# A change to a kernel

A Trainium2 kernel in raw Bass. Each change is traced through the code before it is run; then its result is given, and at the end why.

## The inputs

From the reference program:

~~~python
D_MODEL = 1024
BATCH = 1
SEQ = 512
DEPTH = 1
CHUNK = 64
N_MEM = 256
HEAD_DIM = 64
D_MIX = D_MODEL
FOX_HEADS = D_MIX // 2 // HEAD_DIM
CHK_HEADS = D_MIX // 2 // HEAD_DIM
D_FOX = FOX_HEADS * HEAD_DIM
D_CHK = CHK_HEADS * HEAD_DIM
LEFT_CHUNKS = 8
BAND = (LEFT_CHUNKS + 1) * CHUNK
MAX_REL = 128
N_REL = 2 * MAX_REL + 1
Q_BLOCK = 128
MEM_HEADS = 4
MEM_HEAD_DIM = D_MODEL // MEM_HEADS
D_FF = 4 * D_MODEL
EPS = 1e-6
D_IN = 3 * D_FOX + FOX_HEADS + 3 * D_CHK
DEPTH_2 = 2
N_MIXERS = 2
CONV_WIDTH = 31
HGRN_HEADS = 8
HGRN_DK = D_MODEL // HGRN_HEADS
HGRN_DV = D_MODEL // HGRN_HEADS
FORGET_DIM = HGRN_HEADS * HGRN_DK
D_FF_2 = 4 * D_MODEL
N_CONV_LAYERS = (DEPTH_2 + 1) // 2
N_HGRN_LAYERS = DEPTH_2 // 2
_drawn_inputs = setup_inputs
def setup_inputs(seed=0):
    out = dict(first_inputs(seed))
    for name, value in second_inputs(seed + 1).items():
        if name != "x":
            out[name + "_2"] = value
    return out
def setup_inputs(seed=0):
    import zlib
    import numpy as np
    out = dict(_drawn_inputs(seed))
    spreads = {}
    factors = {'norm1_g_2': 6.932,
     'norm2_g_2': 3.176,
     'ada_b_2': 4.649,
     'conv_dw_b_2': 25.792,
     'conv_ln_g_2': 8.0,
     'conv_ln_b_2': 45.76,
     'hgrn_lb_logits_2': 8.0,
     'hgrn_gn_g_2': 8.0}
    for name, (base, spread) in spreads.items():
        noise = np.random.default_rng([zlib.crc32(name.encode()), seed]).standard_normal(out[name].shape)
        drawn = base * np.exp(spread * noise) if base else spread * noise
        out[name] = __import__('jax').numpy.asarray(drawn.astype(out[name].dtype))
    for name, factor in factors.items():
        out[name] = (out[name] * factor).astype(out[name].dtype)
    return out
~~~

## The kernel

This version passes the check below. Parts that the changes do not touch are left out, as marked.

~~~python
import itertools
from contextlib import ExitStack
import numpy as np
import concourse.bass as bass
from concourse import mybir
F = mybir.dt.float32
FR = mybir.dt.float32r
U32 = mybir.dt.uint32
ALU = mybir.AluOpType
ACT = mybir.ActivationFunctionType
AX = mybir.AxisListType
ADD, MUL, SUB, MAX, MIN = ALU.add, ALU.mult, ALU.subtract, ALU.max, ALU.min
T = 512
KB = 8
# ... lines 15 to 29 left out
for _name, _w in [("mix_pre", 8), ("bf", 1), ("eps", 1), ("mix_out", 8), ("mix_post", 8), ("mem_kv", 8), ("mem_pre", 8), ("mem_post", 8),
                  ("ff_pre", 8), ("ff_post", 8), ("n1", 16), ("n2", 16), ("ada_b", 96), ("dw", 8 * TAPS),
# ... lines 32 to 40 left out
    def up(self, *key, by=1):
        self.value += by
        self.of[key] = self.value
        return self.sem, by
    def at(self, *key):
        return self.sem, self.of[key] if self.counted else 0
# ... lines 47 to 49 left out
    def wait_ge(self, sem, value):
        if self.e is not None and self.met.get(id(sem), 0) < value:
            self.met[id(sem)] = value
            self.e.wait_ge(sem, value)
# ... lines 54 to 56 left out
    def wait_ge(self, sem, value):
        return self
# ... lines 59 to 63 left out
    def put(self, i, *events):
        self.free.append((i, events))
# ... lines 66 to 127 left out
class Schedule:
# ... lines 129 to 131 left out
        self.lin, self.obk, self.tmps = Slots(6), Slots(2), Slots(NTMP)
# ... lines 133 to 137 left out
    def do(self, kind, **kw):
        kw["kind"] = kind
        self.items.append(kw)
# ... lines 141 to 222 left out
    def seam(self, tag, name, k0, c0, src, ev, norm):
        n = self.take(name, k0, c0 + 128 * (KB - 2), 256)
        scale = norm["scale"](0)
        for half in range(2):
            for m in range(2):
# ... lines 228 to 230 left out
                for k in range(0, KB, 2):
                    self.do("lin", nc=256, src=src, half=half, split=False, parts=[p], ks=(k, k + 1))
                    yield 0.25
                    if half and m == 0 and k == 2:
                        norm["close"](0)
# ... lines 236 to 242 left out
                self.lin.put(b, *((*e, *cols(half)[1]) for e in ev(tag, j, b, half)))
                if half and m == 0:
                    next(scale)
                    next(scale)
        run(scale)
    def fresh_tm(self, tag, name, k0, c0, src, ev, between):
        n = self.take(name, k0, c0, 256, ahead=False)
        parts = []
        for i in range(4):
            b, after = self.lin.get()
            parts.append(dict(i=i, b=b, after=after, key=("lin", tag, i)))
        self.do("lin_tm", n=n, src=src, parts=parts[:2], ks=range(3), half=0)
        between()
        self.highs(n + NSPLIT)
        self.do("lin_tm", n=n, src=src, parts=parts[:2], ks=range(3, KB), half=0)
        self.do("lin_tm", n=n, src=src, parts=parts[2:], ks=range(KB), half=1)
        self.piece_done[n] = parts[-1]["key"]
        for p in parts:
            self.lin.put(p["b"], *ev(tag, p["i"], 0, p["b"], p["key"]))
    def linear_tm(self, tag, name, k0, c0, ncols, src, ev, width=T, keep=False):
        for c in range(0, ncols, 256):
            n = self.take(name, k0, c0 + c, 256, keep=keep)
            for i in range(width // 128):
                b, after = self.lin.get()
                parts = [dict(i=i, b=b, after=after, key=("lin", tag, c, i))]
                self.do("lin_tm", n=n, src=src, parts=parts, ks=range(4))
                yield 1.0
                if i == 1:
                    self.lows(1 if keep else 99)
                self.do("lin_tm", n=n, src=src, parts=parts, ks=range(4, KB))
                if i == width // 128 - 1:
                    self.piece_done[n] = parts[0]["key"]
                self.lin.put(b, *ev(tag, i, c, b, parts[0]["key"]))
                yield 1.0
    def square(self, tag, j, blk, after, last=False, by="pool", half=None):
        if last:
            s, free = self.tmps.get() if half != 1 else (self.tail[0], ())
            self.tail = (s, ("act", "sq", tag, j))
            self.do("square", tag=tag, j=j, blk=blk, s=s, after=after, free=free, add=None, half=half)
            return
        if self.nsq == 0:
            self.do("square", tag=tag, j=j, blk=blk, s=None, after=after, free=self.acc, add=None, half=None)
            self.acc = (("act", "sq", tag, j),)
        else:
            s, free = self.tmps.get() if half != 1 else (self.part[0], ())
            self.do("square", tag=tag, j=j, blk=blk, s=s, after=after, free=free, add=self.acc, by=by, half=half)
            self.to_add = dict(tag=tag, j=j, s=s, add=self.acc)
            if half == 0:
                self.part = (s, ((by, "acc", tag, j, 0),))
                return
            self.tmps.put(s, (by, "acc", tag, j))
            self.acc = ((by, "acc", tag, j),)
        self.nsq += 1
    def close(self, tag, size, busy=0, out=None):
        b, after = self.lin.get()
        total, tail, key = self.acc, self.tail, ("mm", "sum", tag)
        self.tail = None
        if tail is not None:
# ... lines 301 to 307 stand in the diff
            self.do("busy", tag=tag, n=busy, b=b, after=after)
            self.lin.put(b, ("mm", "busy", tag))
            self.acc = (("mm", "busy", tag),)
    def close_half(self, tag, size, half, out=None):
        b, after = self.lin.get()
        key, tail = ("mm", "sum", tag), self.tail
        self.do("close", tag=tag, size=size, b=b, after=after, total=self.acc if half else self.part[1], tail=tail, key=key,
                rstd_free=() if half else self.rstd_free, out=out, half=half)
        self.lin.put(b, ("act", "ln", tag) if half else ("act", "ln", tag, 0))
        if half:
            self.tail = None
            self.tmps.put(tail[0], key)
            self.acc, self.nsq = (key,), 0
    def softmax(self, us, add):
        for u in us:
            u["c"] = 4 * (self.ncol % 16)
            self.ncol += 1
        self.do("soft_max", us=us, add=add)
        yield
        self.do("soft_exp", us=us, add=add)
        yield
        self.do("soft_div", us=us, add=add)
    def pair(self, g, p, rows):
        blk, id_ = 4 * g + p, (g, p, rows[-1])
        if rows[0] == 0:
            self.ob[g, p] = self.obk.get()
        o, ofree = self.ob[g, p]
        heads = [[dict(g=g, h=2 * p + x, i=i, w=128 * (i + 1), c0=128 * (i * (i + 1) - rows[0] * (rows[0] + 1)) // 2,
                       pb=64 * x, id=(g, 2 * p + x, i), pid=id_, sc=self.chead[g, 2 * p + x]) for i in rows]
                 for x in range(2)]
        us = [u for both in zip(*heads) for u in both]
        wait = []
        for units in heads:
            b, free = self.lin.get()
            wait += free
            for u in units:
                u["b"] = b
        self.do("scores", us=us, blk=blk, id=id_, after=wait)
        for units in heads:
            slot, free = self.lslots.get()
            for u in units:
                u["l"], u["lfree"] = slot, free
                self.do("bias", u=u)
        yield
        steps = self.softmax(us, True)
        next(steps)
        for units in heads:
            self.lin.put(units[0]["b"], ("dve", "max", units[-1]["id"]))
        yield
        yield from steps
        yield
        for units in heads:
            b, free = self.lin.get()
            for u in units:
                u["b2"] = b
                self.do("turn", u=u, after=free if u is units[0] else ())
            self.lslots.put(units[0]["l"], ("mm", "turn", units[-1]["id"]))
        yield
        for x, units in enumerate(heads):
            slot, free = self.pslots.get()
            for u in units:
                u["p"] = slot
            self.do("turned", u=units[-1], pfree=free, w=sum(u["w"] for u in units))
            self.lin.put(units[0]["b2"], ("act" if x else "dve", "turned", units[-1]["id"]))
        yield
        self.do("values", us=us, g=g, o=o, id=id_, last=[units[-1] for units in heads], ofree=ofree if rows[0] == 0 else ())
        for units in heads:
            self.pslots.put(units[0]["p"], ("mm", "out", id_))
        if rows[-1] == 3:
            self.do("heads", blk=blk, o=o, id=id_)
# ... lines 378 to 383 stand in the diff
            self.chead[0, h] = 2 * (p % 2) + h % 2
            self.do("decay", h=h, sc=self.chead[0, h], n=p // 2 + 1,
                    cfree=(("pool", "bias", (0, h - 4, 3)),) if p > 1 else ())
    def rels(self, p):
        for h in (2 * p, 2 * p + 1):
            self.chead[1, h] = h % 2
            self.do("rel", h=h, sc=h % 2, after=(("dve", "max", (1, h - 2, 3)) if p else ("pool", "bias", (0, h + 4, 3)),))
    def pairs(self):
        self.do("rows")
        self.tmps.put(self.gate_slots[0], ("rows",))
        self.decays(0)
        for g in range(2):
            for p in range(4):
                if g == 0 and p < 3:
                    self.decays(p + 1)
                elif g == 0:
                    self.rels(0)
                else:
                    if p:
                        self.rels(p)
                    for h in (2 * p, 2 * p + 1):
                        self.do("rel_mask", h=h, sc=h % 2)
                for rows in ((0, 1), (2,), (3,)):
                    yield self.pair(g, p, rows)
    def post_pre(self, tag, nxt, src):
        self.close(tag, 1024, busy=BUSY)
        add = {}
        for j in range(KB):
            self.do("post", tag=tag, src=src, j=j, rb=None, z=None)
            if j:
                self.do("pre_lo", tag=tag, nxt=nxt, j=j - 1)
            self.do("post_x", tag=tag, src=src, j=j, pool=False, z=None)
            self.do("pre_hi", tag=tag, nxt=nxt, j=j)
            if j < 4:
                self.to_add = None
                self.square(nxt, j, ("xT", j), (self.x_event(tag, j),), by="dve")
                add[j + 2], self.to_add = self.to_add, None
            if add.get(j) is not None:
                self.do("add_square", **add[j])
        self.do("pre_lo", tag=tag, nxt=nxt, j=KB - 1)
        def rest():
            for j in range(4, KB):
                self.square(nxt, j, ("xT", j), (self.x_event(tag, j),))
        self.beside = rest
        self.rstd_free = (("dve", "post", tag, KB - 1),)
    def x_event(self, tag, j):
        pool = tag == "ff_post" and j in BY_POOL
        return ("pool" if pool else "dve", "x", tag, j)
    def join_part(self, j):
        for kind, key in (("cross", ("dve", "cross")), ("gsq", ("act", "gsq"))):
            s, free = self.tmps.get() if j else (None, ())
            self.do(kind, j=j, s=s, free=free)
            if j == KB - 1:
                self.tails[kind] = s
            elif j:
                self.tmps.put(s, ("dve" if kind == "cross" else "pool", kind + "_sum", j))
    def join(self):
# ... lines 441 to 445 left out
        self.lin.put(by, ("act", "ln", "ff_post"))
# ... lines 447 to 449 left out
        b, after = self.lin.get()
# ... lines 451 to 462 left out
        for j in range(KB):
            s, free = self.tmps.get()
            self.do("mod", tag="c1", j=j, s=s, half=None, after=(*free, self.x_event("ff_post", j)))
# ... lines 466 to 469 left out
            if j == 2:
                self.tmps.put(w, ("act", "ln", "c1"))
        self.lin.put(rb, ("dve", "post", "ff_post", KB - 1))
        self.rstd_free = (("dve", "mod", "c1", KB - 1),)
    def scale(self, tag, before, half):
        end = (0,) if half == 0 else ()
        held = None
        for j in range(KB):
            s, free = self.tmps.get()
            self.do("mod", tag=tag, j=j, s=s, half=half,
                    after=(*free, (*self.x_event(before, j), *(end if j >= KB - 2 else ()))))
# ... lines 481 to 489 left out
    def half_norm(self, tag, before):
# ... lines 491 to 493 left out
        return dict(close=lambda half: self.close_half(tag, 1024, half), scale=lambda half: self.scale(tag, before, half),
                    second=second)
    def ffn(self, tag, w1, r1, w2, r2, src, scaled, ev2, between=None, norm=None):
# ... lines 497 to 507 left out
        for q in range(4):
            yield from self.linear((tag, 1, q), w1, r1, 1024 * q, 1024, src, to_hidden(q),
                                   before=(lambda: self.close(tag, 1024)) if scaled and q == 0 else None,
# ... lines 511 to 515 left out
    def to_x(self, tag, gate, before, last, part=0):
        def ev(t, j, b, half=None):
            key = ("dve", "x", tag if last else (tag, part), j)
            self.do("resid", tag=tag, part=part, lin=t, gate=gate, j=j, b=b, half=half, key=key,
                    after=(self.x_event(before, j) if part == 0 else ("dve", "x", (tag, part - 1), j),))
# ... lines 521 to 524 left out
    def build(self):
        do = self.do
# ... lines 527 to 542 left out
        b, after = self.lin.get()
# ... lines 544 to 563 left out
        def close_first():
# ... lines 565 to 567 left out
            self.close("mix", 1024)
# ... lines 569 to 633 left out
        for j in range(KB):
            if j == 2:
                self.close("chk", 512)
# ... lines 637 to 660 left out
        queries = (self.linear("mq", "w_mq", 0, 0, 1024, ("h", "mem_pre"), to_mq,
                        before=lambda: self.close("mem_pre", 1024), fresh=4, hold=5))
# ... lines 663 to 691 left out
        outward = self.linear("w_mo", "w_mo", 0, 0, 1024, ("h", "mo"), to_block("mem_post"), fresh=2, step=1)
# ... lines 693 to 698 left out
        self.post_pre("mem_post", "ff_pre", "ymix")
# ... lines 700 to 733 left out
        run(weave(self.ffn("ff_pre", "w_ff1", 0, "w_ff2", 0, ("h", "ff_pre"), True, to_y), ada(CHUNKS[0]), RM, start=-12.0))
# ... lines 735 to 880 left out
        self.tmps.put(s2, ("act", "ln", "ln"))
        b, after = self.lin.get()
# ... lines 883 to 1035 left out
        for h in range(KB - 1):
            size = 12 + (8 if h in values_at else 4 * len(gates_at[h])) - (lead if h == 0 else 0)
            alongside(scan(h), self.paced(beside_scan(h)) if h else first, [size / sum(pace) * p for p in pace])
# ... lines 1039 to 1087 left out
        run(self.ffn("mlp2", "mlp1", 1024, "mlp2", 4096, ("h", "m2"), False, to_last, between=m2["second"],
                     norm=dict(close=close_final, scale=scale_final)))
        close_final(1)
        run(scale_final(1))
def build_program(nc, a):
    plan = Schedule()
    with ExitStack() as ctx:
# ... lines 1095 to 1111 left out
        s_mm = Flag(sem("s_psum_ready"))
        s_whi, s_wlo, s_wlo_pool = (Flag(sem(f"s_weight_{n}")) for n in ("high", "low", "low_by_pool"))
        s_hi, s_lo = Flag(sem("s_block_high")), Flag(sem("s_block_low"))
        s_act, s_dve, s_pool = Flag(sem("s_act_tile")), Flag(sem("s_dve_tile")), Flag(sem("s_pool_tile"))
# ... lines 1116 to 1132 left out
        banks = [ctx.enter_context(nc.psum_tensor(f"bank{i}", [128, T], F)) for i in range(8)]
# ... lines 1134 to 1144 left out
        with ExitStack() as st:
            st.enter_context(nc.sbuf_tensor("keep", [128, 26, T], F))
            mP = sb(st, "mP", [128, 2, 2, T])
        with ExitStack() as st:
# ... lines 1149 to 1152 left out
            xsq = sb(st, "xsq", [128, T])
# ... lines 1154 to 1189 left out
        def by_pool(n):
            name, k0, c0, nc_ = plan.pieces[n]
# ... lines 1192 to 1196 left out
        def piece(n):
            name, k0, c0, nc_ = plan.pieces[n]
# ... lines 1199 to 1205 left out
        def first_half(x):
            name, k0, c0, nc_ = plan.pieces[0]
# ... lines 1208 to 1210 left out
        GAIN = {"mem_pre": "mem_pre", "ff_pre": "ff_pre", "mix_post": "mix_post", "mem_post": "mem_post",
# ... lines 1212 to 1217 left out
        def copied(blk):
            return LANDED * sum(16 if direct(i) else 4 for i in range(blk % 2, blk + 1, 2))
# ... lines 1220 to 1228 left out
        def event(ev):
            if ev[0] == "x":
                return s_x[ev[1]], LANDED
            if ev[0] == "rows":
                return s_rows, LANDED
            return flags[ev[0]].at(*ev[1:])
# ... lines 1235 to 1249 left out
        def half(h, g, plane, c0, ln):
            return view(hX, 2048 * (h % 2) + 512 * plane + c0, [[2 * g, ln // (2 * g)], [g + 512, 2], [1, g]])
        def tensor_program(pe):
            mm = pe.e.matmul
            for it in plan.items:
                kind = it["kind"]
                for ev in it.get("after", ()) if kind in ("scores", "turn", "mscores", "mturn", "mvalues", "close",
# ... lines 1257 to 1318 left out
                elif kind == "close" and it["total"] is not None:
# ... lines 1320 to 1327 left out
                    m.then_inc(*s_mm.up("sum", it["tag"], *end))
# ... lines 1329 to 1512 left out
        def scalar_program(act):
# ... lines 1514 to 1518 left out
                    act.e.preload_act_table_set(name)
            tables(ROOT)
            for i in range(4):
                act.e.dma_start(xT[:, 2 * i:2 * i + 2, :], a["x"][:, 2 * i:2 * i + 2, :]).then_inc(s_x[i], LANDED)
                if i == 0:
                    act.e.dma_start(*first_half(1)).then_inc(s_first[1], LANDED)
            for it in plan.items:
                kind = it["kind"]
                if kind == "weight_hi":
                    n = it["n"]
                    if n >= len(plan.pieces):
                        continue
                    r, s, w = piece(n)
                    act.wait_ge(*landed(n))
                    if n >= NSPLIT:
                        act.wait_ge(*s_mm.at(*plan.piece_done[n - NSPLIT]))
                    for x, c in enumerate((slice(0, w // 2), slice(w // 2, w))):
                        do(wH[:, s, c], raw[:, r, c], ACT.Copy).then_inc(*s_whi.up(n, x))
                elif kind == "first_hi":
                    q = it["q"]
                    c = slice(512 * q, 512 * q + 512)
                    act.wait_ge(s_first[q // 2], LANDED)
                    do(wH[:, 0, c], raw[:, 0, c], ACT.Copy).then_inc(*s_whi.up(0, q))
                elif kind == "split0":
                    j = it["j"]
                    act.wait_ge(s_x[j // 2], LANDED)
                    act.wait_ge(s_vec0, LANDED)
                    do(hH[:, j, :], xT[:, j, :], ACT.Copy, scale=vc("mix_pre", j)).then_inc(*s_hi.up("mix", j))
                elif kind == "square":
                    for ev in it["free"]:
                        act.wait_ge(*event(ev))
                    out = nacc[:] if it["s"] is None else tmp[:, it["s"], :]
                    c, end = cols(it["half"])
                    for ev in it["after"]:
                        act.wait_ge(*event((*ev, *end)))
                    do(out[:, c], block(*it["blk"])[:, c], ACT.Square).then_inc(*s_act.up("sq", it["tag"], it["j"], *end))
                elif kind == "close_rows":
                    out = small[:, 224:228]
                    act.wait_ge(*s_mm.at("rows", it["tag"]))
                    act.wait_ge(s_vec0, LANDED)
                    do(out, banks[it["b"]][:, 0:4], ACT.Ln, bias=vc("eps", 0), scale=1.0 / 1024).then_inc(
                        *s_act.up("rows", it["tag"]))
                    act.wait_ge(*s_act.at("rows", it["tag"]))
                    do(out, out, ACT.Exp, scale=-0.5).then_inc(*s_act.up("row_rstd", it["tag"]))
                elif kind == "close":
                    r = rstd[:]
                    if it["tag"] == "fox":
                        r = yr[:]
                        act.wait_ge(*s_pool.at("bias", (0, 7, 3)))
                    else:
                        for ev in it["rstd_free"]:
                            act.wait_ge(*event(ev))
                    root = banks[it["out"][0]][:] if it["out"] else r
                    for ev in it["out"][1] if it["out"] else ():
                        act.wait_ge(*event(ev))
                    c, end = cols(it["half"])
                    act.wait_ge(*event((*it["key"], *end)))
                    do(r[:, c], banks[it["b"]][:, c], ACT.Ln, bias=vc("eps", 0), scale=1.0 / it["size"]).then_inc(
# ... lines 1577 to 1585 stand in the diff
                elif kind == "out" and it["by"] == "act":
                    store(act, it)
                elif kind == "out_gain":
                    j = it["j"]
                    act.wait_ge(*s_act.at("sq", "m2x", j))
                    do(xT[:, j, :], xT[:, j, :], ACT.Copy, scale=vc("final", j)).then_inc(*s_act.up("out_gain", j))
                elif kind == "gsq":
                    j = it["j"]
                    for ev in it["free"]:
                        act.wait_ge(*event(ev))
                    act.wait_ge(*s_dve.at("y", 3, j))
                    if j == 0:
                        act.wait_ge(*s_dve.at("ada", CHUNKS[0][-1], KB - 1, 1))
                    do(tmp[:, it["s"], :] if j else qsum, yff[:, j, :], ACT.Square, scale=vc("ff_post", j)).then_inc(
                        *s_act.up("gsq", j))
                elif kind == "join":
                    for ev in it["rstd_free"]:
                        act.wait_ge(*event(ev))
                    act.wait_ge(*s_mm.at("join", "y"))
                    do(rstd[:], banks[it["by"]][:], ACT.Ln, bias=vc("eps", 0), scale=1.0 / 1024).then_inc(
                        *s_act.up("ln", "ff_post"))
                    for ev in it["root_free"]:
                        act.wait_ge(*event(ev))
                    for ev in it["sum_free"]:
                        act.wait_ge(*event(ev))
                    act.wait_ge(*s_act.at("ln", "ff_post"))
                    do(tmp[:, it["w"], :], rstd[:], ACT.Exp, scale=-0.5).then_inc(*s_act.up("root", "ff_post"))
                    do(banks[it["rb"]][:], rstd[:], ACT.Exp, scale=-0.5).then_inc(*s_act.up("rstd", "ff_post"))
                    act.wait_ge(*s_act.at("rstd", "ff_post"))
                    act.wait_ge(*s_dve.at("join", 4))
                    do(rstd[:], tmp[:, it["w"], :], ACT.Ln, bias=vc("eps", 0), scale=1.0 / 1024).then_inc(
                        *s_act.up("ln", "c1"))
                    act.wait_ge(*s_act.at("ln", "c1"))
                    do(rstd[:], rstd[:], ACT.Exp, scale=-0.5).then_inc(*s_act.up("rstd", "c1"))
                elif kind == "ev_v":
                    g, i, c = it["g"], it["i"], it["c"]
                    act.wait_ge(*s_mm.at(*it["lin"]))
                    act.wait_ge(*s_act.at("row_rstd", "mix"))
                    do(vt[:, g, i, c:c + 256], banks[it["b"]][:, 0:256], ACT.Copy, scale=small[:, 224 + i:225 + i]).then_inc(
                        *s_act.up("v", g, i, c))
                elif kind == "ev_gate":
                    z, e = tmp[0:8, it["s1"], :], tmp[0:8, it["s2"], :]
                    for ev in it["after"]:
                        act.wait_ge(*event(ev))
                    act.wait_ge(*s_dve.at("gate", 2))
                    do(e, z, ACT.Abs).then_inc(*s_act.up("gate", 1))
                    act.wait_ge(*s_act.at("gate", 1))
                    do(e, e, ACT.Exp, scale=-1.0).then_inc(*s_act.up("gate", 2))
                    act.wait_ge(*s_act.at("gate", 2))
                    do(e, e, ACT.Ln, bias=1.0).then_inc(*s_act.up("gate", 3))
                elif kind == "soft_exp":
                    for u in it["us"]:
                        c = u["c"]
                        nm, rs = small[:, c + 1:c + 2], small[:, c + 2:c + 3]
                        c0 = u.get("c0", 0)
                        L = Lb[:, u["l"], c0:c0 + u["w"]]
                        act.wait_ge(*s_dve.at("neg", u["id"]))
                        do(L, L if it["add"] else banks[u["b"]][:, 0:u["w"]], ACT.Exp, bias=nm, accum_out=rs).then_inc(
                            *s_act.up("exp", u["id"]))
                elif kind == "turned":
                    u = it["u"]
                    if u["pb"]:
# ... lines 1648 to 1650 left out
                        do(PTb[:, u["p"], 0:it["w"]], banks[u["b2"]][:, 0:it["w"]], ACT.Copy).then_inc(
# ... lines 1652 to 1659 left out
                elif kind == "mem_split":
# ... lines 1661 to 1665 left out
                    do(hH[:, j, 0:256], blk, ACT.Copy, scale=vc("mem_kv", j)).then_inc(*s_hi.up("mem", j))
# ... lines 1667 to 1671 left out
                elif kind == "ev_mv":
# ... lines 1673 to 1676 left out
                    do(mvv[:, i, c:c + 256], banks[it["b"]][:, 0:256], ACT.Copy, scale=mr[:, 256 + i:257 + i]).then_inc(
                        *s_act.up("mv", i, c))
                elif kind == "mix_norm":
# ... lines 1680 to 1682 left out
                    do(hH[:, j, :], tmp[:, it["s"], :], ACT.Copy).then_inc(*s_hi.up("y", j))
                elif kind == "ev_block":
# ... lines 1685 to 1687 left out
                    do(ymix[j], banks[it["b"]][:], ACT.Copy).then_inc(*s_act.up("y", tag, j))
                elif kind == "pre_hi":
                    j = it["j"]
                    act.wait_ge(*event(plan.x_event(it["tag"], j)))
                    do(hH[:, j, :], xT[:, j, :], ACT.Copy, scale=vc(GAIN[it["nxt"]], j)).then_inc(*s_hi.up(it["nxt"], j))
                elif kind == "mturned":
# ... lines 1694 to 1698 left out
                    do(mP[:, u["p"], :, 128 * i:128 * i + 128], banks[u["b2"]][:, 0:256].rearrange("p (j t) -> p j t", j=2),
                       ACT.Copy).then_inc(*s_act.up("turned", u["id"]))
                elif kind == "mvalues":
# ... lines 1702 to 1704 left out
                    do(hH[:, blk, :], banks[6 + it["o"]][:], ACT.Copy).then_inc(*s_hi.up("mo", blk))
                elif kind == "hidden":
# ... lines 1707 to 1719 left out
                    elif tag == "ff_pre":
                        act.wait_ge(*event(plan.x_event("mem_post", KB - 1)))
                        act.wait_ge(*event(plan.x_event("mem_post", 0)))
# ... lines 1723 to 1725 left out
                    do(hidH[:, j, :], r, ACT.Copy).then_inc(*s_hi.up(tag, q, j))
                elif kind == "ev_y" and it["q"] == 0:
                    j = it["j"]
                    act.wait_ge(*s_mm.at("lin", it["lin"], j))
                    do(yff[:, j, :], banks[it["b"]][:], ACT.Copy).then_inc(*s_act.up("y", 0, j))
# ... lines 1731 to 1735 left out
                elif kind == "ada_sum":
# ... lines 1737 to 1740 left out
                    do(arow[:], banks[it["b"]][:], ACT.Copy).then_inc(*s_act.up("arow", ch))
# ... lines 1742 to 1780 left out
                elif kind == "ln_mean":
# ... lines 1782 to 1784 left out
                    do(tmp[:, it["s"], :], banks[it["b"]][:], ACT.Copy, scale=1.0 / (128 * EARLY)).then_inc(*s_act.up("mu"))
# ... lines 1786 to 1794 left out
                elif kind == "ln_root":
# ... lines 1796 to 1798 left out
                    do(rstd[:], tmp[:, it["s2"], :], ACT.Ln, bias=vc("eps", 0)).then_inc(*s_act.up("ln", "ln"))
                    act.wait_ge(*s_act.at("ln", "ln"))
                    do(rstd[:], rstd[:], ACT.Exp, scale=-0.5).then_inc(*s_act.up("rstd", "ln"))
                    tables(SILU)
                elif kind == "ln_out":
# ... lines 1804 to 1808 left out
                    do(hH[:, j, :], y, ACT.Copy).then_inc(*s_hi.up("c2", j))
# ... lines 1810 to 1817 left out
                elif kind == "ev_hv":
                    i, c = it["i"], it["c"]
                    act.wait_ge(*s_mm.at(*it["lin"]))
                    act.wait_ge(*event(plan.x_event("m1x", KB - 1)))
                    do(hv[:, i, c:c + 256], banks[it["b"]][:, 0:256], ACT.Copy).then_inc(*s_act.up("hv", i, c))
# ... lines 1823 to 1828 left out
                elif kind == "sig_z":
# ... lines 1830 to 1832 left out
                    if h < 2:
                        act.wait_ge(*event(plan.x_event("m1x", KB - 1)))
# ... lines 1835 to 1840 left out
                elif kind == "gather":
# ... lines 1842 to 1849 left out
                    do(tmp[:, it["s"], :].rearrange("p (n u j) -> p n u j", u=2, j=g), half(h, g, 0, 0, T),
                       ACT.Copy).then_inc(*s_act.up("gather", h, g))
                elif kind == "diag":
# ... lines 1853 to 1855 left out
                    act.wait_ge(*event(plan.x_event("m1x", KB - 1)))
                    act.wait_ge(*s_mm.at("diag", h))
                    do(hC[:, h % 2, :], banks[it["b"]][:, 0:256], ACT.Copy).then_inc(*s_act.up("put", h))
                elif kind == "spread":
# ... lines 1860 to 1864 left out
                    for c in range(2):
                        do(view(hS, 512 * x + 64 * c, [[128, 4], [1, 64]], 64 * c, 64),
                           hC[64 * c:64 * c + 64, x, :].rearrange("p (i t) -> p i t", i=4), ACT.Copy).then_inc(
                            *s_act.up("spread", h, c))
                elif kind == "off":
# ... lines 1870 to 1873 left out
                    act.wait_ge(*event(plan.x_event("m1x", KB - 1)))
                    act.wait_ge(*s_mm.at("level", h, lev))
                    for c in range(2):
                        do(view(hS, 512 * x + 64 - 64 * c, [[128, 4], [1, 64]], 64 * c, 64),
                           bank[64 * c:64 * c + 64, 0:256].rearrange("p (i t) -> p i t", i=4), ACT.Copy).then_inc(
                            *s_act.up("off", h, lev, c))
                elif kind == "turn_keys":
# ... lines 1881 to 1884 left out
                    do(hK[:, h % 2, d, :], banks[it["b"]][:, 0:384], ACT.Copy).then_inc(*s_act.up("turned_keys", h, d))
                elif kind == "states":
# ... lines 1887 to 1890 left out
                    do(hR[:, h % 2, d, 0:128], banks[it["b"]][:, 0:128], ACT.Copy).then_inc(*s_act.up("state", h, d, 0))
                elif kind == "hsq":
                    h = it["h"]
                    act.wait_ge(*event(plan.x_event("m1x", KB - 1)))
# ... lines 1895 to 1911 left out
                elif kind == "ho_split":
# ... lines 1913 to 1916 left out
                    do(hH[:, j, :], ho[:, j, :], ACT.Copy).then_inc(*s_hi.up("ho", j))
                    if j == KB - 2:
                        tables(ROOT)
        def vector_program(dve):
            e = dve.e
            for it in plan.items:
                kind = it["kind"]
                if kind == "weight_lo":
                    n = it["n"]
                    if n >= len(plan.pieces) or by_pool(n):
# ... lines 1927 to 1999 left out
                                dve.wait_ge(*s_pool.at("rel", u["h"]))
                                add = cneg[:, u["sc"], 384 - 128 * u["i"]:512]
                            e.tensor_tensor_reduce(L, ps, add, 1.0, -3.0e38, ADD, MAX, mx).then_inc(
                                *s_dve.up("max", u["id"]))
                        else:
                            e.tensor_reduce(mx, ps, AX.X, MAX).then_inc(*s_dve.up("max", u["id"]))
                    for u in it["us"]:
                        mx, nm = small[:, u["c"]:u["c"] + 1], small[:, u["c"] + 1:u["c"] + 2]
                        dve.wait_ge(*s_dve.at("max", u["id"]))
                        e.tensor_scalar(nm, mx, -1.0, None, MUL).then_inc(*s_dve.up("neg", u["id"]))
                elif kind == "soft_div":
                    for u in it["us"]:
                        rs, rr = small[:, u["c"] + 2:u["c"] + 3], small[:, u["c"] + 3:u["c"] + 4]
                        dve.wait_ge(*s_act.at("exp", u["id"]))
                        e.reciprocal(rr, rs).then_inc(*s_dve.up("rec", u["id"]))
                    for u in it["us"]:
                        c0 = u.get("c0", 0)
                        rr, L = small[:, u["c"] + 3:u["c"] + 4], Lb[:, u["l"], c0:c0 + u["w"]]
                        dve.wait_ge(*s_dve.at("rec", u["id"]))
                        e.tensor_scalar(L, L, rr, None, MUL).then_inc(*s_dve.up("div", u["id"]))
                elif kind == "turned":
                    u = it["u"]
                    if u["pb"] == 0:
                        for ev in it["pfree"]:
                            dve.wait_ge(*event(ev))
                        dve.wait_ge(*s_mm.at("turn", u["id"]))
                        e.tensor_copy(PTb[:, u["p"], 0:it["w"]], banks[u["b2"]][:, 0:it["w"]]).then_inc(
                            *s_dve.up("turned", u["id"]))
                elif kind == "heads":
                    dve.wait_ge(*s_mm.at("out", it["id"]))
                    e.tensor_copy(qk[:, it["blk"], :], banks[6 + it["o"]][:]).then_inc(*s_dve.up("y", it["blk"]))
                elif kind == "mem_split":
                    j = it["j"]
                    dve.wait_ge(s_mem[j // 2], LANDED)
                    dve.wait_ge(s_vec, LANDED)
                    dve.wait_ge(*s_hi.at("mem", j))
                    e.scalar_tensor_tensor(out=hL[:, j, 0:256], in0=memx[j // 2][:, j % 2, :], scalar=vc("mem_kv", j),
                                           in1=hH[:, j, 0:256].bitcast(F), op0=MUL, op1=SUB).then_inc(*s_lo.up("mem", j))
                elif kind == "ev_mk":
                    j = it["j"]
                    dve.wait_ge(*s_mm.at("lin", it["lin"], j))
                    dve.wait_ge(*s_act.at("mr"))
                    dve.wait_ge(*s_lo.at("mem", 7))
                    dve.wait_ge(*s_pool.at("macc", 7))
                    e.tensor_tensor(mkv[:, j, :], banks[it["b"]][:, 0:256], mr[:, 0:256], MUL).then_inc(*s_dve.up("mk", j))
                elif kind == "mix_norm":
                    j = it["j"]
                    for ev in it["after"]:
                        dve.wait_ge(*event(ev))
                    if j < 4:
                        dve.wait_ge(*s_act.at("rstd", "fox"))
                    else:
                        dve.wait_ge(*s_act.at("rstd", "chk"))
                    dve.wait_ge(*s_dve.at("y", j))
                    e.scalar_tensor_tensor(out=tmp[:, it["s"], :], in0=qk[:, j, :], scalar=vc("mix_out", j),
                                           in1=yr[:] if j < 4 else rstd[:], op0=MUL, op1=MUL).then_inc(
                        *s_dve.up("ynorm", j))
                elif kind == "mix_lo":
# ... lines 2058 to 2063 stand in the diff
                        dve.wait_ge(*event(ev))
                    dve.wait_ge(*s_dve.at("y", 3, j))
                    dve.wait_ge(*event(plan.x_event("mem_post", j)))
                    if j == 0:
                        dve.wait_ge(*s_dve.at("ada", CHUNKS[0][-1], KB - 1, 1))
                    out = tmp[:, it["s"], :] if j else psum
                    e.scalar_tensor_tensor(out=out, in0=yff[:, j, :], scalar=vc("ff_post", j), in1=xT[:, j, :],
                                           op0=MUL, op1=MUL).then_inc(*s_dve.up("cross", j))
                    if 0 < j < KB - 1:
                        dve.wait_ge(*s_dve.at("cross", j))
                        e.tensor_tensor(psum, psum, out, ADD).then_inc(*s_dve.up("cross_sum", j))
                elif kind == "join":
                    w, root = tmp[:, it["w"], :], banks[it["rb"]][:]
                    dve.wait_ge(*s_act.at("root", "ff_post"))
                    dve.wait_ge(*s_mm.at("join", "q"))
                    e.tensor_tensor(w, banks[it["bq"]][:], w, MUL).then_inc(*s_dve.up("join", 0))
                    dve.wait_ge(*s_mm.at("join", "p"))
                    dve.wait_ge(*s_dve.at("join", 0))
                    e.scalar_tensor_tensor(out=w, in0=banks[it["bp"]][:], scalar=2.0, in1=w, op0=MUL, op1=ADD).then_inc(
                        *s_dve.up("join", 1))
                    dve.wait_ge(*s_act.at("rstd", "ff_post"))
# ... lines 2085 to 2091 stand in the diff
                elif kind == "post":
                    tag, j = it["tag"], it["j"]
                    y = block(it["src"], j)
                    dve.wait_ge(*s_act.at("rstd", tag))
                    dve.wait_ge(*(s_dve.at("y", 3, j) if tag == "ff_post" else s_act.at("y", tag, j)))
                    for ev in it.get("after", ()):
                        dve.wait_ge(*event(ev))
                    e.scalar_tensor_tensor(out=y if it["z"] is None else banks[it["z"]][:], in0=y, scalar=vc(GAIN[tag], j),
                                           in1=rstd[:] if it["rb"] is None else banks[it["rb"]][:], op0=MUL,
                                           op1=MUL).then_inc(*s_dve.up("post", tag, j))
                elif kind == "post_x" and not it["pool"]:
                    tag, j = it["tag"], it["j"]
                    dve.wait_ge(*s_dve.at("post", tag, j))
                    if tag == "mix_post":
                        dve.wait_ge(s_x[j // 2], LANDED)
                    else:
                        dve.wait_ge(*event(plan.x_event("mem_post" if tag == "ff_post" else "mix_post", j)))
                    z = block(it["src"], j) if it["z"] is None else banks[it["z"]][:]
                    e.tensor_tensor(xT[:, j, :], xT[:, j, :], z, ADD).then_inc(*s_dve.up("x", tag, j))
                elif kind == "add_square":
                    dve.wait_ge(*s_act.at("sq", it["tag"], it["j"]))
                    for ev in it["add"]:
                        dve.wait_ge(*event(ev))
                    e.tensor_tensor(nacc[:], nacc[:], tmp[:, it["s"], :], ADD).then_inc(*s_dve.up("acc", it["tag"], it["j"]))
                elif kind == "pre_lo":
                    j = it["j"]
                    dve.wait_ge(*s_hi.at(it["nxt"], j))
                    dve.wait_ge(*event(plan.x_event(it["tag"], j)))
                    e.scalar_tensor_tensor(out=hL[:, j, :], in0=xT[:, j, :], scalar=vc(GAIN[it["nxt"]], j),
                                           in1=hH[:, j, :].bitcast(F), op0=MUL, op1=SUB).then_inc(*s_lo.up(it["nxt"], j))
                elif kind == "ev_mq":
                    j = it["j"]
                    dve.wait_ge(*s_mm.at("lin", it["lin"], j))
                    dve.wait_ge(*s_act.at("rstd", "mem_pre"))
                    e.scalar_tensor_tensor(out=mq[j], in0=banks[it["b"]][:], scalar=0.0625, in1=rstd[:],
                                           op0=MUL, op1=MUL).then_inc(*s_dve.up("mq", j))
                elif kind == "mvalues":
                    blk = 2 * it["h"] + it["d"]
                    dve.wait_ge(*s_hi.at("mo", blk))
                    e.tensor_tensor(hL[:, blk, :], banks[6 + it["o"]][:], hH[:, blk, :].bitcast(F), SUB).then_inc(
                        *s_lo.up("mo", blk))
                elif kind == "hidden":
                    tag, q, j, r = it["tag"], it["q"], it["j"], tmp[:, it["s"], :]
                    if it["scaled"]:
                        for ev in it["after"]:
                            dve.wait_ge(*event(ev))
                        dve.wait_ge(*s_mm.at("lin", it["lin"], j))
                        dve.wait_ge(*s_act.at("rstd", tag))
                        e.scalar_tensor_tensor(out=r, in0=banks[it["b"]][:], scalar=0.0, in1=rstd[:], op0=MAX,
                                               op1=MUL).then_inc(*s_dve.up("relu", tag, q, j))
                    else:
                        dve.wait_ge(*s_act.at("relu", tag, q, j))
                        e.tensor_tensor(r, r, r, MUL).then_inc(*s_dve.up("hsq", tag, q, j))
                elif kind == "hidden_lo":
                    tag, q, j, r = it["tag"], it["q"], it["j"], tmp[:, it["s"], :]
                    dve.wait_ge(*s_hi.at(tag, q, j))
                    e.tensor_tensor(hidL[:, j, :], r, hidH[:, j, :].bitcast(F), SUB).then_inc(*s_lo.up(tag, q, j))
                elif kind == "ev_y" and it["q"]:
# ... lines 2150 to 2153 left out
                elif kind == "ada":
# ... lines 2155 to 2157 left out
                    if k == 0:
# ... lines 2159 to 2161 left out
                        else:
                            dve.wait_ge(*event(plan.x_event("mem_post", KB - 1)))
# ... lines 2164 to 2207 left out
                elif kind == "ev_u":
# ... lines 2209 to 2211 left out
                    dve.wait_ge(*event(plan.x_event("ff_post", KB - 1)))
                    dve.wait_ge(*event(plan.x_event("ff_post", KB - 2)))
# ... lines 2214 to 2255 left out
                elif kind == "ln_out":
                    j = it["j"]
                    y = yc[:, j, :]
                    dve.wait_ge(*s_act.at("rstd", "ln"))
# ... lines 2260 to 2353 left out
                elif kind == "hnorm":
                    h = it["h"]
                    dve.wait_ge(*s_act.at("hr", h))
                    dve.wait_ge(*event(plan.x_event("m1x", KB - 1)))
# ... lines 2358 to 2368 left out
                elif kind == "out" and it["j"] >= OUT_POOL:
# ... lines 2370 to 2372 left out
                    dve.wait_ge(*event((*plan.x_event("m2x", j), *(end if j >= KB - 2 else ()))))
                    e.scalar_tensor_tensor(out=xT[:, j, c], in0=xT[:, j, c], scalar=vc("final", j), in1=banks[it["rb"]][:, c],
                                           op0=MUL, op1=MUL).then_inc(*s_dve.up("out", j, *end))
        def pool_program(pool):
            e = pool.e
            e.memset(rstd[:], 0.0).then_inc(*s_pool.up("clear"))
            for it in plan.items:
                kind = it["kind"]
                if kind == "weight_lo":
                    n = it["n"]
                    if n >= len(plan.pieces) or not by_pool(n):
# ... lines 2384 to 2427 left out
                elif kind == "post_x" and it["pool"]:
# ... lines 2429 to 2433 left out
                    else:
                        pool.wait_ge(*event(plan.x_event("mem_post" if tag == "ff_post" else "mix_post", j)))
# ... lines 2436 to 2442 left out
                elif kind == "pads":
                    pool.wait_ge(*event(plan.x_event("ff_post", KB - 1)))
                    pool.wait_ge(*event(plan.x_event("ff_post", KB - 2)))
# ... lines 2446 to 2476 left out
        def sync_program(sp):
            dma = sp.e.dma_start
            def fetch(n):
                name, k0, c0, nc_ = plan.pieces[n]
# ... lines 2481 to 2493 left out
            for it in plan.items:
                kind = it["kind"]
                if kind == "weight_hi" and 1 < it["n"] < len(plan.pieces) - 1:
                    fetch(it["n"] + 1)
                elif kind == "rows":
                    sp.wait_ge(*s_dve.at("gate", 6))
                    dma(a["rows"], tmp[0:8, plan.gate_slots[0], :]).then_inc(s_rows, LANDED)
# ... lines 2501 to 2515 left out
                elif kind == "ada_load":
# ... lines 2517 to 2519 left out
                    if n < 2:
                        sp.wait_ge(*event(plan.x_event("mem_post", KB - 1)))
# ... lines 2522 to 2526 left out
                elif kind == "pads":
                    sp.wait_ge(*event(plan.x_event("ff_post", KB - 1)))
                    sp.wait_ge(*event(plan.x_event("ff_post", KB - 2)))
# ... lines 2530 to 2538 left out
                elif kind == "masks":
                    sp.wait_ge(*event(plan.x_event("m1x", KB - 1)))
# ... lines 2541 to 2621 left out
~~~

## The check

Each version is built for the chip and then run in the instruction-level simulator with its race detector on. The run must end, and the outputs must be finite and agree with the reference within bounds. A version can fail by a data race, a semaphore race, a deadlock, NaN or inf, wrong values, a read of memory that it has not written, or a refusal by the build. The simulator fills memory that was never written with NaN and refuses most reads of bytes that still belong to an earlier tile.

## Change 1, to the kernel above

~~~diff
--- before.py
+++ after.py
@@ -301,7 +301,7 @@
             self.tmps.put(tail[0], key)
         self.do("close", tag=tag, size=size, b=b, after=after, total=total, tail=tail, key=key, rstd_free=self.rstd_free,
                 out=out, half=None)
-        self.lin.put(b, ("act", "xsq" if tag == "ff_pre" else "ln", tag))
+        self.lin.put(b, ("dve", "xsq", tag) if tag == "ff_pre" else ("act", "ln", tag))
         self.acc, self.nsq = (key,), 0
         if busy:
             b, after = self.lin.get()
@@ -378,6 +378,7 @@
             self.obk.put(o, ("dve", "y", blk))
             self.square("fox" if g == 0 else "chk", p, ("qk", blk), (("dve", "y", blk),), last=p == 3)
             if g == 0 and p == 3:
+                yield
                 self.close("fox", 512)
     def decays(self, p):
         for h in (2 * p, 2 * p + 1):
@@ -1577,9 +1578,6 @@
                         *s_act.up("ln", it["tag"], *end))
                     act.wait_ge(*s_act.at("ln", it["tag"], *end))
                     do(root[:, c], r[:, c], ACT.Exp, scale=-0.5).then_inc(*s_act.up("rstd", it["tag"], *end))
-                    if it["tag"] == "ff_pre":
-                        act.wait_ge(*event(plan.x_event("mem_post", KB - 1)))
-                        do(xsq[:], banks[it["b"]][:], ACT.Copy).then_inc(*s_act.up("xsq", it["tag"]))
                     if it["tag"] == "final":
                         act.wait_ge(*s_act.at("rstd", "final", *end))
                         do(r[:, c], r[:, c], ACT.Exp, scale=-0.5).then_inc(*s_act.up("rstd_sb", "final", *end))
@@ -2058,6 +2056,10 @@
                     j = it["j"]
                     dve.wait_ge(*s_hi.at("y", j))
                     e.tensor_tensor(hL[:, j, :], tmp[:, it["s"], :], hH[:, j, :].bitcast(F), SUB).then_inc(*s_lo.up("y", j))
+                elif kind == "close" and it["tag"] == "ff_pre":
+                    dve.wait_ge(*event(plan.x_event("mem_post", KB - 1)))
+                    dve.wait_ge(*s_act.at("ln", it["tag"]))
+                    e.tensor_copy(xsq[:], banks[it["b"]][:]).then_inc(*s_dve.up("xsq", it["tag"]))
                 elif kind == "cross":
                     j = it["j"]
                     for ev in it["free"]:
@@ -2085,7 +2087,7 @@
                     dve.wait_ge(*s_dve.at("join", 1))
                     e.tensor_tensor(w, root, w, MUL).then_inc(*s_dve.up("join", 2))
                     dve.wait_ge(*s_dve.at("join", 2))
-                    dve.wait_ge(*s_act.at("xsq", "ff_pre"))
+                    dve.wait_ge(*s_dve.at("xsq", "ff_pre"))
                     e.tensor_tensor(w, w, xsq[:], ADD).then_inc(*s_dve.up("join", 3))
                     dve.wait_ge(*s_dve.at("join", 3))
                     e.tensor_scalar(w, w, 0.0, None, MAX).then_inc(*s_dve.up("join", 4))
~~~

### Trace

1. Hunks in order.
- `close`: for `ff_pre` the lin bank b is released on `("dve","xsq",tag)` instead of `("act","xsq",tag)`.
- `pair`: a `yield` before `self.close("fox", 512)`; touches item order, a lin bank, `self.acc`, `self.nsq`, `self.tail`, a tmp slot, `nacc`, `yr`.
- ScalarE `close`: the copy of bank b into `xsq` goes, with its wait on `x_event("mem_post", 7)`.
- VectorE: new `close`/`ff_pre` branch, `tensor_copy(xsq, banks[b])`, increments `s_dve` `xsq`.
- VectorE `join`: waits on `s_dve.at("xsq","ff_pre")`.

2. Operands. The source is a [128, 512] fp32 PSUM bank, the destination `xsq` is [128, T] in SBUF. One PSUM input, an SBUF output; legal for VectorE. No new memory.

3. Is the bank complete when VectorE reads it? The matmul does `s_mm.up("sum", tag)`; ScalarE waits `event((*it["key"], *end))` before Ln, and Ln increments `("ln","ff_pre")` on completion. The copy waits `s_act.at("ln", it["tag"])`, so the sum has landed through that chain.

4. Do ScalarE and VectorE meet in bank b? The Trainium skill, PSUM — Partial Sum Buffer, states that two engines in one bank and quadrant collide even when both read. Ln is finished by step 3. The Exp reads `r = rstd` and writes `root`, which is `r` because `self.close(tag, 1024)` passes no `out`. Bank b is VectorE's alone during the copy.

5. Bank release. The next matmul into b waits `("dve","xsq","ff_pre")`, which follows `ln`, so both readers are covered. The key is recorded in `s_dve.of` by the new `up`, and `event` resolves it through `flags["dve"]`. Flag values are recounted by `up`; no constant depends on the count.

6. Does `xsq` overwrite live bytes? Its aliases are declared in left-out lines. The old write was guarded by `x_event("mem_post", 7)` = `("dve","x","mem_post",7)` plus ScalarE's position after `ln`. The new one carries the same wait, now on its own semaphore and raised by a `post_x` earlier in the queue, and the `ln` wait covers ScalarE work up to Ln. Only the Exp on `rstd` is no longer ahead of it, and that touches `rstd` alone.

7. Removed wait on ScalarE. Later ScalarE work that relied on it: `hidden` for `ff_pre` prints its own `act.wait_ge(*event(plan.x_event("mem_post", KB - 1)))`, and `pre_hi` for j = 7 already waits the same event earlier in the queue. The squares in `rest()` wait `x_event(tag, j)` too. The ordering survives.

8. Can the new VectorE wait close a cycle? It waits on the Ln of the same item. Ln needs the `sum` matmul of the same item, and `rstd_free` = `("dve","post","mem_post",7)` and the pool additions of squares 4 to 7, emitted by earlier items. The following VectorE `hidden` already waits `s_act.at("rstd", tag)`, later than `ln`. A matmul waiting for the release is a later item. No edge points forwards in item order.

9. Read of `xsq` in `join`: written by the new copy long before, and `dve.wait_ge(*s_dve.at("xsq","ff_pre"))` names that write, or `met` skips it after a larger `s_dve` wait.

10. The `yield`. `pair(0,3,(3,))` emits `heads`, then `square("fox", 3, last=True)`, which takes a tmp slot into `self.tail`, then now pauses one step. Can another generator disturb `acc`, `nsq`, `tail` in that step? The next `square` from `pair` is `("chk", 0)`, at the end of `pair(1,0,(3,))`, three pairs later. `pair(1,0,(0,1))` and `(1,0,(2,))` have `rows[-1]` 1 and 2 and emit no square. A pair reaches its tail after six yields, and `(1,0,(3,))` starts three starts after `(0,3,(3,))`, so with any stagger of one step or more it is still short of its tail. The driver of `pairs()` and whatever it weaves in are left out.

11. What the delay does to slots. `close` takes `self.lin.get()` one step later, receiving whichever of six banks is first free with its events in `after`, and returns it at once with `("act","ln","fox")`. The tail tmp slot is held one step longer; `pair` itself takes no tmps. Here the item that raises a slot's event is emitted before the slot is taken again, so waits still point backwards.

12. `yr` and its readers. ScalarE's `fox` close still waits `s_pool.at("bias", (0, 7, 3))`, emitted earlier. `mix_norm` for j < 4 waits `s_act.at("rstd","fox")` and comes after the pairs. The `("chk", 0)` square, with `nsq` reset to 0, waits `free=self.acc` = `("mm","sum","fox")` before overwriting `nacc`.

13. Weighing. No fault appears in the printed lines. The riskiest new access is VectorE's read of bank b beside ScalarE, closed by `dve.wait_ge(*s_act.at("ln", it["tag"]))`. Residual doubt lies in the unseen aliases of `xsq` and the driver of `pairs()`. The version should pass.

Verdict before the run: it passes the check (chance of passing: 85 in 100).

### Result

The version passed the check.

## Why change 1 passed

A near version failed with a data race:

~~~text
PsumBankConflict: PSUM bank conflict (core 0): Activation READ(bank3) and the earlier DVE READ(bank3) both use PSUM bank 3, partitions 0-31, and nothing orders them: the earlier instruction is DVE instruction #628 and engine Activation is only synchronized with DVE instructions through #623.
Prior Instruction I-2376 : DVE TensorCopy wait:S[s_psum_ready]>=242 out=[dt.float32@xsq_set:[[512, 128], [1, 512]]] in=[dt.float32@bank3_set:[[512, 128], [1, 512]]]  update:S[s_dve_tile]++1
[cut]
~~~

From that version to this one:

~~~diff
--- before.py
+++ after.py
@@ -302,5 +302,5 @@
         self.do("close", tag=tag, size=size, b=b, after=after, total=total, tail=tail, key=key, rstd_free=self.rstd_free,
                 out=out, half=None)
-        self.lin.put(b, ("act", "ln", tag), *((("dve", "xsq", tag),) if tag == "ff_pre" else ()))
+        self.lin.put(b, ("dve", "xsq", tag) if tag == "ff_pre" else ("act", "ln", tag))
         self.acc, self.nsq = (key,), 0
         if busy:
@@ -2059,5 +2059,5 @@
                 elif kind == "close" and it["tag"] == "ff_pre":
                     dve.wait_ge(*event(plan.x_event("mem_post", KB - 1)))
-                    dve.wait_ge(*s_mm.at("sum", it["tag"]))
+                    dve.wait_ge(*s_act.at("ln", it["tag"]))
                     e.tensor_copy(xsq[:], banks[it["b"]][:]).then_inc(*s_dve.up("xsq", it["tag"]))
                 elif kind == "cross":
~~~

The riskiest place is the moved copy. ScalarE's Ln reads `banks[it["b"]]` in `close`, and VectorE's new `tensor_copy(xsq[:], banks[it["b"]][:])` reads the same bank. Before the change both reads were ScalarE's, so no second engine read the bank. The deciding rule comes from the Trainium skill, PSUM — Partial Sum Buffer: two engines in one bank and quadrant collide, read against read included. The message agrees.

`dve.wait_ge(*s_act.at("ln", it["tag"]))` keeps it right. Ln has waited for the `sum` matmul and increments on completion, so this one wait gives both finished data and a free bank.

The near version waited `s_mm.at("sum", ...)` instead, seen in the message as `wait:S[s_psum_ready]>=242` on I-2376, the TensorCopy from bank3 into xsq. Both engines then wait on the same matmul and nothing orders them with each other. ScalarE is synchronized only through DVE #623, and the copy is #628. The excerpt does not name the Activation read, but the `ff_pre` Ln is the one ScalarE read of that bank between the `sum` matmul and the bank's release, and ordering the copy after it removed the conflict.

The release hunk does not bear on this. The near version released on both `ln` and `xsq`; here `xsq` follows `ln`, so one event covers both readers.

The pass settles nothing about the chip; not run there.

The trace in hindsight. Step 4 decided it, with step 3: it cited the read-against-read rule and closed it on the `ln` wait, the line the near version lacks.



Steps 6 and 10 rested on left-out lines: the aliases of `xsq` and the driver of `pairs()`. Step 8 names pool additions and step 5 the `flags` table, both unprinted. The pass settles the alias and driver doubts for the simulated run.

To carry over. When a PSUM read moves from ScalarE to VectorE while ScalarE still reads that bank, check that the moved read waits on ScalarE's last access to the bank, or ScalarE's read on the moved one, not just both on the producing matmul, and that the bank's release event follows both readers.
